# A change to a kernel

A Trainium2 kernel in raw Bass. Each change is traced through the code before it is run; then its result is given, and at the end why.

## The inputs

From the reference program:

~~~python
D_MODEL = 1024
BATCH = 1
SEQ = 512
DEPTH = 1
N_BRANCH = 3
MIX_W = D_MODEL // 2
RWKV_HEAD = 64
RWKV_HEADS = MIX_W // RWKV_HEAD
RWKV_DECAY_RANK = 64
RWKV_A_RANK = 64
RWKV_G_RANK = 128
RWKV_GN_EPS = RWKV_HEAD * 1e-5
S5_GROUP = 16
S5_GROUPS = MIX_W // S5_GROUP
S5_STATE = 64
GLA_HEADS = 4
GLA_DV = MIX_W // GLA_HEADS
GLA_DK = GLA_DV // 2
GLA_GATE_RANK = 16
GLA_GATE_NORM = 16.0
GLA_CHUNK = 64
N_MEM = 256
XA_HEADS = 4
XA_HEAD = D_MODEL // XA_HEADS
D_FF = 2816
CONV_W = 3
NORM_EPS = 1e-6
RWKV_SIZES = (MIX_W, MIX_W, MIX_W, RWKV_DECAY_RANK, RWKV_A_RANK, RWKV_G_RANK)
RWKV_COLS = 3 * MIX_W + RWKV_DECAY_RANK + RWKV_A_RANK + RWKV_G_RANK
S5_COLS = MIX_W
GLA_SIZES = (GLA_HEADS * GLA_DK, GLA_HEADS * GLA_DK, MIX_W, GLA_GATE_RANK, MIX_W)
GLA_COLS = 2 * GLA_HEADS * GLA_DK + 2 * MIX_W + GLA_GATE_RANK
GATE_COLS = N_BRANCH * D_MODEL
IN_SIZES = (RWKV_COLS, S5_COLS, GLA_COLS, GATE_COLS)
N_IN = RWKV_COLS + S5_COLS + GLA_COLS + GATE_COLS
DEPTH_2 = 2
def setup_inputs(seed=0):
    out = dict(first_inputs(seed))
    for name, value in second_inputs(seed + 1).items():
        if name != "x":
            out[name + "_2"] = value
    return out
def setup_inputs(seed=0):
    import zlib
    import numpy as np
    out = dict(_drawn_inputs(seed))
    spreads = {}
    factors = {'rw_w_up': 3.807,
     'rw_a0': 4.933,
     'rw_k_k': 8.0,
     'rw_k_a': 8.0,
     'rw_ln_w': 8.0,
     'rw_ln_b': 8.0,
     's5_a_re': 64.0,
     's5_a_im': 40.856,
     's5_b_re': 58.808,
     's5_b_im': 57.624,
     's5_c_re': 58.96,
     's5_c_im': 57.256,
     's5_log_step': 42.312,
     's5_b_glu': 8.0,
     'gla_norm': 8.0,
     'norm_mem': 8.0,
     'norm_xattn': 8.0,
     'norm_ffn': 3.951,
     'ffn_conv_b': 3.916,
     'ctx_2': 4.053,
     'norm_mix_w_2': 3.673,
     'attn_q_norm_2': 8.0,
     'attn_k_norm_2': 8.0,
     'hgrn_out_norm_2': 6.91,
     'norm_ffn_w_2': 3.218}
    for name, (base, spread) in spreads.items():
        noise = np.random.default_rng([zlib.crc32(name.encode()), seed]).standard_normal(out[name].shape)
        drawn = base * np.exp(spread * noise) if base else spread * noise
        out[name] = __import__('jax').numpy.asarray(drawn.astype(out[name].dtype))
    for name, factor in factors.items():
        out[name] = (out[name] * factor).astype(out[name].dtype)
    return out
~~~

## The kernel

This version passes the check below. Parts that the changes do not touch are left out, as marked.

~~~python
import itertools
import math
from contextlib import ExitStack, contextmanager
import numpy as np
import concourse.bass as bass
from concourse import mybir
from concourse.alu_op_type import AluOpType as ALU
F32 = mybir.dt.float32
F32R = mybir.dt.float32r
ACT = mybir.ActivationFunctionType
AX = mybir.AxisListType
P = 128
# ... lines 13 to 32 left out
ADA_TILES = 2 * 6 * DT
ADA_WIDE = 512
ADA_QUADS = ADA_TILES * P // (4 * ADA_WIDE)
ADA_GROUPS = ADA_QUADS * DT
VECS = [("norm_mix", 8), ("mu", 16), ("w0", 4), ("a0", 4), ("k_k", 4), ("k_a", 4), ("r_k", 4),
        ("ln_w", 4), ("ln_b", 4), ("s5_are", 16), ("s5_aim", 16), ("s5_step", 16), ("s5_d", 4),
        ("b_glu", 4), ("gk_b", 2), ("gla_norm", 1), ("norm_mem", 8), ("norm_xattn", 8),
        ("norm_ffn", 8), ("conv0", FT * 2), ("conv1", FT * 2), ("conv2", FT * 2), ("conv_b", FT * 2),
        ("norm_final", 8), ("c", 16), ("ada_b", 96), ("nmix2", 16), ("nffn2", 16), ("q_norm", 1),
        ("k_norm", 1), ("lb0", 8), ("lb1", 8), ("out_norm", 8), ("final2", 8)]
VCOL, NV = {}, 0
for _n, _w in VECS:
    VCOL[_n] = NV
    NV += _w
CONSTS = [("ident", 128), ("ones", 128), ("pair", 128), ("swap", 128), ("le", 64), ("lt", 64),
          ("lt16", 64), ("gt16", 64), ("gt32", 64), ("gt64", 64), ("id64", 64), ("reset", 768)]
CCOL, NC_ = {}, 0
for _n, _w in CONSTS:
    CCOL[_n] = NC_
    NC_ += _w
RW_SLOTS = (12, 13, 14, 4, 5, 6, 7, 0, 1, 2, 3, 8, 9, 10, 11)
SECTIONS = [("w_rw", 5, 3 * DT * P), ("gates0", 2, 4096), ("branch0", 1, 4096),
            ("w_s5", 1, 4096), ("glu", 1, 2048), ("gates1", 2, 4096), ("branch1", 1, 4096),
            ("w_gla", 3, 4096), ("gates2", 2, 4096), ("branch2", 1, 4096),
            ("w_out", 2, 4096), ("wk", 2, 4096), ("wv", 2, 4096), ("wq", 2, 4096), ("wo", 2, 4096), ("ffn_up", 11, 4096),
            ("ffn_down", 8, FT * P), ("q2", 2, 4096), ("k2", 1, 2048), ("v2", 1, 2048), ("wo2", 2, 4096),
            ("ffn_up2a", 4, 4096), ("ffn_down2a", 8, 8 * P), ("ffn_up2b", 4, 4096), ("ffn_down2b", 8, 8 * P),
            ("ffn_up2c", 3, 4096), ("ffn_down2c", 8, 6 * P), ("hgrn", 2 * DT, 3 * DT * P), ("wo3", 2, 4096),
            ("ffn_up3", 11, 4096), ("ffn_down3", 8, FT * P)]
class Count:
    def __init__(self, sem):
        self.sem, self.base = sem, 0
    def at(self, k, i=None, per=0):
        return self.base + k if i is None else i * per + (self.base + k)
def counted_turn(k, pe):
    pe.sem_inc(k.count("turns_taken").sem, 1)
class Steps:
    def __init__(self, eng, count):
        self.eng, self.sem, self.n, self.i, self.per = eng, count.sem, count.base, None, 0
    def tick(self):
        self.n += 1
        return 1
    def now(self):
        return self.n if self.i is None else self.i * self.per + self.n
    @contextmanager
    def loop(self, n, per):
        start = self.n
        with self.eng.Fori(0, n) as i:
            self.i, self.per = i, per
            yield i
        assert self.n - start == per, (self.n - start, per)
        self.i, self.n = None, start + n * per
class Kernel:
    def __init__(self, nc, dram, out, upto):
        self.nc, self.dram, self.out, self.upto = nc, dram, out, upto
        self.ctx = ExitStack()
        self.counts, self.made = {}, {}
        self.place = {}
        g = 0
        self.stream = []
        for name, n, size in SECTIONS:
            self.place[name] = g
            self.stream += [(name, i, size) for i in range(n)]
            g += n
        self.used = 0
        self.tiles = 0
    def sb(self, name, shape, ctx=None, dtype=F32):
        self.made[name] = self.made.get(name, 0) + 1
        if self.made[name] > 1:
            name += f"_{self.made[name]}"
        return (ctx or self.ctx).enter_context(self.nc.sbuf_tensor(name, shape, dtype))
    def count(self, name):
        if name not in self.counts:
            self.counts[name] = Count(self.ctx.enter_context(self.nc.semaphore(name)))
        return self.counts[name]
    def vec(self, name, t=0, w=1):
        return self.V[:, VCOL[name] + t:VCOL[name] + t + w]
    def const(self, name, a=0, w=None):
        w = dict(CONSTS)[name] if w is None else w
        return self.K[:, CCOL[name] + a:CCOL[name] + a + w]
# ... lines 113 to 119 stand in the diff
    def engine(self, eng, name, ends):
        return Steps(eng, self.count(name))
    def load_slot(self, sp, g):
        name, i, size = self.stream[g]
        sp.dma_start(self.ring[:, g % 2, 0:size], self.dram[name][i]).then_inc(self.slot_loaded[g % 2].sem, 16)
def program(nc, dram, out, park, upto=99):
    k = Kernel(nc, dram, out, upto)
    k.park = park
    with k.ctx:
        build(k)
def build(k):
    nc = k.nc
    k.V = k.sb("vectors", [P, NV])
    k.K = k.sb("constants", [P, NC_])
    k.X = k.sb("residual", [P, DT, T])
    k.ring = k.sb("ring", [P, 2, SLOT])
    k.MOD = k.sb("modulation", [P, ADA_TILES, 2])
    k.root_gain = k.sb("root_of_squared_gain", [P, DT])
    k.BANKS = k.ctx.enter_context(nc.psum_tensor("banks", [P, 8, 512], F32))
    k.PS = [k.BANKS[:, b, :] for b in range(8)]
    k.eps = {x: k.sb(f"eps{n}", [P, 1]) for n, x in enumerate((NORM_EPS, GN_EPS, 1e-12, 1e-5, 1.0, 0.25))}
    k.slot_loaded = [k.count("slot_loaded_even"), k.count("slot_loaded_odd")]
    k.tile_ready = k.count("tile_ready")
    k.emptied = {"vector": k.count("emptied_by_vector"), "scalar": k.count("emptied_by_scalar")}
    for c in k.emptied.values():
        c.base = 8
    k.dve_steps = k.count("vector_steps")
    k.act_steps = k.count("scalar_steps")
    k.pe_steps = k.count("tensor_steps")
    k.pool_steps = k.count("gpsimd_steps")
    inputs_loaded = k.count("inputs_loaded")
    k.arena1 = ExitStack()
    with k.arena1:
        first_block(k, inputs_loaded)
    if k.upto >= 20:
        k.arena2 = ExitStack()
        with k.arena2:
            second_block(k)
    store(k)
def store(k):
    stored, summed = k.count("output_stored"), k.count("squares_summed")
    rooted, made = k.count("result_rooted"), k.count("result_normed")
    with ExitStack() as s:
        RS = k.sb("result_root", [P, L], s)
        with k.stage() as (block, ends):
            @block.scalar
            def _(a):
                e = k.engine(a, "scalar_steps", ends)
                a.wait_ge(summed.sem, summed.base)
                inverse_root(e, RS[:], k.PS[4], 1.0 / D, k.eps[NORM_EPS])
                a.sem_inc(rooted.sem, 1)
                ends["scalar_steps"] = 2
            @block.vector
            def _(v):
                e = k.engine(v, "vector_steps", ends)
                v.wait_ge(rooted.sem, rooted.at(1))
                for t in range(DT):
                    x = k.X[:, t, LAT]
                    v.scalar_tensor_tensor(x, x, k.vec("final2", t), RS[:], ALU.mult, ALU.mult).then_inc(made.sem, 1)
            @block.sync
            def _(sp):
                for t in range(0, DT, 2):
                    sp.wait_ge(made.sem, made.at(t + 2))
                    sp.dma_start(k.out[:, t:t + 2], k.X[:, t:t + 2, LAT]).then_inc(stored.sem, 16)
                sp.wait_ge(stored.sem, 16 * (DT // 2))
class Split:
    def __init__(self, k, name, width, ctx, first=0, tiles=DT):
        self.first = first
        self.hi = k.sb(name + "_high", [P, tiles, width], ctx, F32R)
        self.lo = k.sb(name + "_low", [P, tiles, width], ctx, F32R)
    def at(self, t, cols, rows=slice(0, P)):
        c = slice(cols.start - self.first, cols.stop - self.first)
        return self.hi[rows, t, c], self.lo[rows, t, c]
    def operand(self, cols):
        return lambda kk: self.at(kk, cols)
def low_part(e, out, x, hi):
    e.eng.tensor_tensor(out, x, hi.bitcast(F32), ALU.subtract).then_inc(e.sem, e.tick())
class Place:
    def __init__(self, lay, s, i, n):
        self.lay, self.s, self.i, self.n = lay, s, i, n
# ... lines 200 to 208 left out
        before = sum(1 for x in lay.owner[:n % lay.per_slot + 1] if x == name) + (n // lay.per_slot) * len(mine)
# ... lines 210 to 262 left out
        self.part, self.scale, self.wait = part, scale, wait
# ... lines 264 to 656 left out
        ends.update(squared=DT, squares_added=1, squares_summed=1, prepared=1)
# ... lines 658 to 705 left out
def at(buf, t, a=None, b=None):
    a = 0 if a is None else a
    b = buf.shape[2] if b is None else b
    if isinstance(t, int):
        return buf[:, t, a:b]
    return buf[:, bass.ds(t, 1), a:b].rearrange("p a n -> p (a n)")
# ... lines 712 to 1223 left out
        S = k.sb("s5_gate", [P, MT, L], s)
# ... lines 1225 to 1235 left out
def s5_states(k, U, Y, s):
# ... lines 1237 to 1243 left out
    ANG = k.sb("s5_angles", [P, 2, 2, L], s)
# ... lines 1245 to 1275 left out
    first_turned, first_reduced = k.count("s5_first_turns_ready"), k.count("s5_first_angles_ready")
    def by_tensor(pe, n):
        pass
    def by_gpsimd(g):
        for i in range(2):
            g.wait_ge(first_turned.sem, first_turned.at(i + 1))
            g.tensor_tensor(ANG[:, i], ANG[:, i], RND[:, i], ALU.subtract).then_inc(first_reduced.sem, 1)
    def by_scalar(e, n):
# ... lines 1284 to 1299 left out
        if n == 3:
            a.wait_ge(first_reduced.sem, first_reduced.at(1))
# ... lines 1302 to 1308 left out
            v.wait_ge(done.sem, done.at(1))
            t(w["mag"], w["t0"], re, ALU.mult).then_inc(e.sem, e.tick())
            v.wait_ge(e.sem, e.now())
            t(w["tau"], w["t0"], im, ALU.mult).then_inc(e.sem, e.tick())
            v.wait_ge(e.sem, e.now())
            v.tensor_scalar(w["tau"], w["tau"], 1.0 / (2 * math.pi), None, ALU.mult).then_inc(e.sem, e.tick())
            v.wait_ge(e.sem, e.now())
            v.tensor_scalar(w["t1"], w["tau"], RMID, RMID, ALU.add, ALU.subtract).then_inc(e.sem, e.tick())
            v.wait_ge(e.sem, e.now())
            t(w["tau"], w["tau"], w["t1"], ALU.subtract).then_inc(e.sem, e.tick())
            v.wait_ge(e.sem, e.now())
            v.sem_inc(ready.sem, 1)
            v.wait_ge(done.sem, done.at(2))
            t(w["sn"], w["sn"], w["mag"], ALU.mult).then_inc(e.sem, e.tick())
            v.wait_ge(e.sem, e.now())
            t(w["sh"], w["sh"], w["sh"], ALU.mult).then_inc(e.sem, e.tick())
            v.wait_ge(e.sem, e.now())
            t(w["sh"], w["sh"], w["mag"], ALU.mult).then_inc(e.sem, e.tick())
            v.wait_ge(e.sem, e.now())
            v.tensor_scalar(w["t0"], w["mag"], -1.0, None, ALU.add).then_inc(e.sem, e.tick())
            v.wait_ge(e.sem, e.now())
            v.scalar_tensor_tensor(w["t0"], w["sh"], -2.0, w["t0"], ALU.mult, ALU.add).then_inc(e.sem, e.tick())
            v.wait_ge(e.sem, e.now())
            t(w["den"], re, re, ALU.mult).then_inc(e.sem, e.tick())
            v.wait_ge(e.sem, e.now())
            t(w["t1"], im, im, ALU.mult).then_inc(e.sem, e.tick())
            v.wait_ge(e.sem, e.now())
            t(w["den"], w["den"], w["t1"], ALU.add).then_inc(e.sem, e.tick())
            v.wait_ge(e.sem, e.now())
            v.reciprocal(w["den"], w["den"]).then_inc(e.sem, e.tick())
            v.wait_ge(e.sem, e.now())
            for out, x, y, op in (("fre", re, im, ALU.add), ("fim", im, re, ALU.subtract)):
                t(w["t1"], w["t0"] if op == ALU.add else w["sn"], re, ALU.mult).then_inc(e.sem, e.tick())
                v.wait_ge(e.sem, e.now())
                t(w[out], w["sn"] if op == ALU.add else w["t0"], im, ALU.mult).then_inc(e.sem, e.tick())
                v.wait_ge(e.sem, e.now())
                t(w[out], w["t1"], w[out], op).then_inc(e.sem, e.tick())
                v.wait_ge(e.sem, e.now())
                t(w[out], w[out], w["den"], ALU.mult).then_inc(e.sem, e.tick())
                v.wait_ge(e.sem, e.now())
            v.memset(UP[:], RMID).then_inc(e.sem, e.tick())
            v.memset(DOWN[:], -RMID).then_inc(e.sem, e.tick())
            v.wait_ge(e.sem, e.now())
            v.sem_inc(ready.sem, 1)
        if n == 1:
            re, im, fre, fim = SC[:, 0], SC[:, 1], *(W[x][:].rearrange("p (t a) -> p t a", a=1).to_broadcast([P, ST, 32])
                                                     for x in ("fre", "fim"))
            part = TMP[:].rearrange("p a (t n) -> p a t n", n=32)
            v.wait_ge(fetched.sem, fetched.at(48))
            t(SCN[:, 0], im, fim, ALU.mult).then_inc(e.sem, e.tick())
            t(SCN[:, 1], re, fim, ALU.mult).then_inc(e.sem, e.tick())
            t(part[:, 0], re, fre, ALU.mult).then_inc(e.sem, e.tick())
            t(part[:, 1], im, fre, ALU.mult).then_inc(e.sem, e.tick())
            v.wait_ge(e.sem, e.now())
            t(SC[:, 0], part[:, 0], SCN[:, 0], ALU.subtract).then_inc(e.sem, e.tick())
            t(SCN[:, 0], SCN[:, 0], part[:, 0], ALU.subtract).then_inc(e.sem, e.tick())
            v.scalar_tensor_tensor(SCN[:, 1], SCN[:, 1], -1.0, part[:, 1], ALU.mult, ALU.subtract).then_inc(e.sem, e.tick())
            v.wait_ge(e.sem, e.now())
    linear(k, "w_s5", [k.H.operand(LAT)], keep, on="scalar", fetch=fetch,
           aside=dict(scalar=by_scalar, vector=by_vector, tensor=by_tensor, gpsimd=by_gpsimd),
           more=dict(small_weights_loaded=48, s5_steps_by_scalar=2, s5_steps_by_vector=2, s5_first_turns_ready=2,
                     s5_first_angles_ready=2))
    with k.stage() as (block, ends):
        @block.gpsimd
        def _(g):
            e = k.engine(g, "gpsimd_steps", ends)
            for i in range(2, ST):
                a = ANG[:, i % 2]
                g.wait_ge(turns.sem, turns.at(i - 1))
                g.wait_ge(turned.sem, turned.at(i - 1))
                g.tensor_tensor(a, a, RND[:, i % 2], ALU.subtract).then_inc(e.sem, e.tick())
                g.wait_ge(e.sem, e.now())
                g.sem_inc(angles.sem, 1)
            ends["gpsimd_steps"] = e.n - k.pool_steps.base
        @block.scalar
        def _(a):
            e = k.engine(a, "scalar_steps", ends)
            for i in range(1, ST):
                if i + 1 < ST:
                    turn(e, i + 1, turns)
# ... lines 1389 to 1394 stand in the diff
                a.wait_ge(gelu.sem, gelu.at(t + 1))
                a.activation(Y[:, t, :], Y[:, t, :], ACT.Gelu_apprx_tanh).then_inc(e.sem, e.tick())
                a.wait_ge(e.sem, e.now())
            ends["scalar_steps"] = e.n - k.act_steps.base
        @block.tensor
        def _(pe):
            def bu(i):
                if i >= 2:
                    pe.wait_ge(driven.sem, driven.at(i - 1))
                r = slice(32 * (i % 4), 32 * (i % 4) + 32)
                for c in range(2):
                    mm = pe.matmul(k.PS[2 * (i % 2) + c][:], SB[r, c, i // 4, :], U[r, i // 4, :])
                mm.then_inc(forced.sem, 1)
            bu(0)
            for i in range(ST):
                if i + 1 < ST:
                    bu(i + 1)
                pe.wait_ge(turned.sem, turned.at(i + 1))
                r = slice(32 * (i % 4), 32 * (i % 4) + 32)
                for n, (w, q) in enumerate(((SC[:, 0], QR[:, 1]), (SCN[:, 0], QI[:, 0]), (SCN[:, 1], QR[:, 0]),
                                            (SCN[:, 1], QI[:, 1]))):
                    mm = pe.matmul(k.PS[4 + i // 4][r, :], w[:, i, :], q, start=(n == 0), stop=(n == 3),
                                   tile_position=(0, 32 * (i % 4)))
                mm.then_inc(summed.sem, 1)
        @block.vector
        def _(v):
            e = k.engine(v, "vector_steps", ends)
            t = v.tensor_tensor
            for i in range(ST):
                if i:
                    v.wait_ge(tables.sem, tables.at(i))
                cs = CS[:, i % 2]
                bre, bim = k.PS[2 * (i % 2)][:], k.PS[2 * (i % 2) + 1][:]
                v.wait_ge(forced.sem, forced.at(i + 1))
                t(IN[:, 0, :], cs[:, 1, :], bre, ALU.mult).then_inc(e.sem, e.tick())
                t(TMP[:, 0, :], cs[:, 0, :], bim, ALU.mult).then_inc(e.sem, e.tick())
                t(IN[:, 1, :], cs[:, 1, :], bim, ALU.mult).then_inc(e.sem, e.tick())
                t(TMP[:, 1, :], cs[:, 0, :], bre, ALU.mult).then_inc(e.sem, e.tick())
                v.wait_ge(e.sem, e.now())
                v.sem_inc(driven.sem, 1)
                t(IN[:, 0, :], IN[:, 0, :], TMP[:, 0, :], ALU.add).then_inc(e.sem, e.tick())
                t(IN[:, 1, :], IN[:, 1, :], TMP[:, 1, :], ALU.subtract).then_inc(e.sem, e.tick())
                v.wait_ge(e.sem, e.now())
                for c in range(2):
                    v.tensor_tensor_scan(Z[:, c, :], W["mag"][:, i:i + 1].to_broadcast([P, L]), IN[:, c, :],
                                         0.0, ALU.mult, ALU.add).then_inc(e.sem, e.tick())
                v.wait_ge(e.sem, e.now())
                if i:
                    v.wait_ge(summed.sem, summed.at(i))
                for c, q in ((0, QR), (1, QI)):
                    t(q[:], cs, Z[:, c:c + 1, :].to_broadcast([P, 2, L]), ALU.mult).then_inc(e.sem, e.tick())
                v.wait_ge(e.sem, e.now())
                v.sem_inc(turned.sem, 1)
            for m in range(MT):
                v.wait_ge(summed.sem, summed.at(4 * m + 4))
                v.scalar_tensor_tensor(Y[:, m, :], U[:, m, :], k.vec("s5_d", m), k.PS[4 + m][:], ALU.mult, ALU.add).then_inc(e.sem, e.tick())
                v.wait_ge(e.sem, e.now())
                v.sem_inc(gelu.sem, 1)
            ends["vector_steps"] = e.n - k.dve_steps.base
        ends.update(turns_ready=ST - 2, angles_ready=ST - 2, tables_ready=ST - 1, drive_used=ST, products_ready=ST,
                    operands_ready=ST, exps_ready=ST, exps_used=MT)
def gla(k, Y, GKD):
    NCK, NP = L // C, L // P
    biased, logged, left, exps = (k.count("gla_" + x) for x in ("gate_biased", "gate_logged", "left_ready", "exps_ready"))
    scaled, made, values = (k.count("gla_" + x) for x in ("operands_scaled", "products_made", "values_turned"))
    fetched, cleared = k.count("small_weights_loaded"), k.count("gla_first_state_cleared")
    evicted = k.emptied["scalar"]
    with ExitStack() as s:
        PG = k.sb("gla_cols", [P, 12, L], s)
        GB = k.sb("gla_decay", [P, 2, L], s)
        KS = k.sb("gla_k_scaled", [P, 2, 2, L], s)
        KI, KL = KS[:, 0], KS[:, 1]
        KT = k.sb("gla_k_tok", [P, NCK, 2, C], s)
        Q = KT[:].rearrange("p c t n -> p (c t n)").rearrange("p (t n) -> p t n", t=2)
        W = k.sb("gla_state_and_v", [P, NCK, 2, 2, P], s)
        R = k.sb("gla_q_and_scores", [P, 2, 2, L], s)
        EE = k.sb("gla_end", [P, 2, NCK], s)
        WG = k.sb("gla_up", [P, 2 * P], s)
        last = GB[:, :, C - 1::C]
        def value_pair(t):
# ... lines 1475 to 1671 left out
        ends.update(gla_updates_made=NCK // 2, gla_states_ready=NCK - 1, gla_outputs_made=4, gla_squares_ready=4,
                    gla_squares_summed=4, gla_roots_ready=4)
# ... lines 1674 to 1948 left out
    def gated(section, rhs, layer, which, parts, kt=DT, tiles=4, back=None, last=True, norms=()):
# ... lines 1950 to 2797 left out
                            v.tensor_scalar(SS[:, d, 0, :], bank(h, ("update", d, 0))[:, 0:P], EC[:, d, c:c + 1], None,
                                            ALU.mult).then_inc(e.sem, e.tick())
# ... lines 2800 to 2986 left out
~~~

## The check

Each version is built for the chip and then run in the instruction-level simulator with its race detector on. The run must end, and the outputs must be finite and agree with the reference within bounds. A version can fail by a data race, a semaphore race, a deadlock, NaN or inf, wrong values, a read of memory that it has not written, or a refusal by the build. The simulator fills memory that was never written with NaN and refuses most reads of bytes that still belong to an earlier tile.

## Change 1, to the kernel above

~~~diff
--- before.py
+++ after.py
@@ -113,7 +113,7 @@
     @contextmanager
     def stage(self):
         ends = {}
-        with self.nc.Block() as block:
+        with self.nc.Block(no_gpsimd_drain=True) as block:
             yield block, ends
         for name, k in ends.items():
             self.count(name).base += k
@@ -1389,6 +1389,8 @@
                 if i >= 2:
                     a.wait_ge(angles.sem, angles.at(i - 1))
                     a.wait_ge(turned.sem, turned.at(i - 1))
+                else:
+                    a.wait_ge(first_reduced.sem, first_reduced.at(0))
                 table(e, i)
                 a.sem_inc(tables.sem, 1)
             for t in range(MT):
~~~

### Trace

1. Inventory.
 - Hunk 1, `stage`: `self.nc.Block()` becomes `self.nc.Block(no_gpsimd_drain=True)`. It touches every stage and no buffer. The bookkeeping `self.count(name).base += k` stays.
 - Hunk 2, scalar loop of the second S5 stage: at i=1 there is a new `a.wait_ge(first_reduced.sem, first_reduced.at(0))` before `table(e, 1)`. It touches the semaphore `s5_first_angles_ready` and guards slot 1 of `ANG`. No shape, bank or address changes.

2. Hunk 1: what did the drain supply? By its name, the flag removes the wait for GpSimd's outstanding work at the end of a block. GpSimd instructions issued in one stage may then still be running in the next, unless a completion increment has been waited for. The Trainium skill (GPSIMD Engine Reference, instruction dispatch) says that completion gates whatever waits on the instruction's semaphore, and that write completion means the data has landed in SBUF. An increment attached to the tensor op is therefore a sound guard.

3. GpSimd work in the linear stage, `by_gpsimd`:
 - i=0: wait `first_turned.at(1)`, then `ANG[:, 0] -= RND[:, 0]`, `.then_inc(first_reduced.sem, 1)`.
 - i=1: wait `first_turned.at(2)`, then `ANG[:, 1] -= RND[:, 1]`, with the same increment.
 From a base of 0 the semaphore reaches 1, then 2. In `by_scalar`, n==3 has `a.wait_ge(first_reduced.sem, first_reduced.at(1))`, so slot 0's result is awaited. No printed line in that stage waits for 2. Can slot 1's subtraction cross the block end? With the drain gone, yes. Its consumers have to be checked.

4. Value of the new wait. `more=dict(... s5_first_angles_ready=2)` declares two increments for the linear stage, and `stage` adds ends to the base. How `linear` merges `more` is left out, but the dict has the same form as `ends`. At the second stage base is 2, so `at(0)` = 2 + 0 = 2. Is `at(0)` an empty wait? No: it asks for both subtractions. Can it hang? Both increments come from instructions already issued on GpSimd, whose own waits need only `first_turned` 1 and 2. The declared `s5_first_turns_ready=2` matches them, so the wait is met.

5. Could different increments meet the wait? Only two increments of this semaphore are printed, both from GpSimd, and the threshold is their full sum. The second stage adds none. No partial count can pass it.

6. Slot 1 in the second stage.
 - Scalar i=1: `turn(e, 2, turns)` comes first, then the new wait for 2, then `table(e, 1)`. The body of `table` is left out; the angle slot it takes is 1. The read follows the landed subtraction.
 - Scalar i=2: `turn(e, 3, turns)` prepares slot 1 again. It is later on the same queue than the wait for 2, so GpSimd's earlier reads of `RND[:, 1]` and write of `ANG[:, 1]` are over.
 - GpSimd i=3 uses slot 1 after `turns.at(2)`, which follows turn 3.

7. Does `turn(e, 2, ...)` at i=1, placed before the new wait, overwrite something still in use? It belongs to slot 0, since GpSimd i=2 uses `ANG[:, 0]` and `RND[:, 0]`. GpSimd's old operation on slot 0 was covered by the n==3 wait for 1 on the same scalar stream. Slot 1's late operation touches disjoint columns. This closes.

8. GpSimd trips in the second stage. At i=2 it waits `turns.at(1)` and `turned.at(1)`, subtracts, then `g.wait_ge(e.sem, e.now())` and `g.sem_inc(angles.sem, 1)`. A middle trip, i=8, waits `turns.at(7)` and `turned.at(7)`. The last, i=15, waits for 14 of each. Every subtraction is complete before its `angles` increment, and scalar at i=15 waits `angles.at(14)`. Nothing from GpSimd is outstanding at this block's end, so later reuse of `ANG` by other tensors is safe. The `RND` reads are complete too.

9. Neighbours of the added wait. For i>=2 the old waits are untouched. At i=1 scalar may block before `tables` is incremented, and vector waits `tables.at(1)` for its trip 1. GpSimd's old subtraction depends on neither, so there is no cycle.

10. Other stages. In `store` no GpSimd block is printed. Any GpSimd work in GLA, the RWKV part, setup and the second block is left out, so whether any leaves an unawaited tail cannot be settled from the printed lines. The new-block convention there would matter in the same way as in step 3. The printed code shows no such tail.

11. Weighing. The riskiest access is scalar's `table(e, 1)` reading `ANG[:, 1]` while the previous stage's subtraction may still run. It is closed by `a.wait_ge(first_reduced.sem, first_reduced.at(0))`, worth 2. The remaining risk is a GpSimd tail in a left-out stage, which would appear as a data race. The forecast is a pass.

Verdict before the run: it passes the check (chance of passing: 79 in 100).

### Result

The version passed the check. It also gave the right result on a Trainium2 chip.

## Why change 1 passed

A near version failed with a data race:

~~~text
RaceCondition: Single-core race (core 0)
READ(s5_angles) without proper synchronization with prior op WRITE(s5_angles) which is Pool instruction #9, but this READ is only synchronized with Pool instructions through #8.
Prior Instruction I-4870 :  PL TensorTensor wait:S[s5_first_turns_ready]>=2 out=[dt.float32@s5_angles_set+1024:[[2048, 128], [1, 1024]]] in=[dt.float32@s5_angles_set+1024:[[2048, 128], [1, 1024]], dt.float32@s5_turns_set+1024:[[2048, 128], [1, 1024]]] op=AluOpType.subtract  update:S[s5_first_angles_ready]++1
[cut]
~~~

From that version to this one:

~~~diff
--- before.py
+++ after.py
@@ -1390,4 +1390,6 @@
                     a.wait_ge(angles.sem, angles.at(i - 1))
                     a.wait_ge(turned.sem, turned.at(i - 1))
+                else:
+                    a.wait_ge(first_reduced.sem, first_reduced.at(0))
                 table(e, i)
                 a.sem_inc(tables.sem, 1)
~~~

The weak place is `ANG[:, 1]` at the stage boundary. In the linear stage, `by_gpsimd` subtracts `RND[:, i]` for i=0 and 1. The printed scalar line there waits only for `first_reduced.at(1)`, which covers slot 0. With `no_gpsimd_drain=True` the block's end no longer holds back the next stage for slot 1's subtraction, and at i=1 the scalar loop skips the `if i >= 2` waits and runs `table(e, 1)`.

The near version lacks only the `else` wait, and its run shows the result: a READ of `s5_angles` synchronized with Pool "through #8", while the prior write is Pool instruction #9. That is I-4870, a subtract at `s5_angles_set+1024`, slot 1, which waits for `s5_first_turns_ready` to reach 2 and increments `s5_first_angles_ready`. The reader is not named; `table(e, 1)` is likely.

The new `a.wait_ge(first_reduced.sem, first_reduced.at(0))` closes it. `s5_first_angles_ready=2` has moved the base by 2, so `at(0)` means both increments. Each is attached to its subtraction, and the Trainium skill's GPSIMD page states that a write's completion, which gates whatever waits on the semaphore, means that the data has landed. Later subtractions are each awaited before `angles` is incremented. The deciding rule, that the reader must be ordered behind the producer's completion once the drain is gone, comes from the code and the message.

The trace in hindsight. The forecast was right. Steps 3, 4 and 6 decided it: slot 1's subtraction can outlive the linear stage, and `at(0)` equals 2 there. The recount agrees: with ST = 16, the last trip i=15 waits for 14 of `turns` and of `turned`, and scalar waits for `angles.at(14)`. Step 4 rested on the left-out merging of `more` in `linear`, and step 6 on the left-out body of `table`. The near message confirms the slot and the semaphore, and the pass supports the threshold. Step 10 left open whether another stage has an unawaited GpSimd tail; the checker found none, and the chip run was right, which alone does not prove an ordering.

To carry over. When the GpSimd drain at block ends is removed, list each GpSimd read or write whose completion no wait in its own stage covers, and check that each conflicting access in a later stage is ordered behind it, here by a wait for its increment, computing `at(0)` from the base after the stage's counts are added.
